# Transformer block: gated feed-forwards, convolution mixer, two attentions, gMLP, output norm

A Trainium2 kernel in raw Bass, and a series of changes to it. Each change is traced through the code, then its result is given.

The kernel runs three feed-forward phases, a convolution and attention mixer, a 16-head attention called fox with a gMLP branch, and a last gated layer, on 512 tokens of 1024 features. Most matmuls, through `mm3`, use operands split into a high and a low part and sum three products in PSUM, mostly in banks that rotate through `k.banks`; `token_chunks` and the chunk functions issue them and defer the evacuation through `k.pending`. Each engine is a `Queue` with one semaphore, each DMA stream a `Slot`, and `after` waits for the tokens that earlier instructions returned. SBUF is placed by hand: `place` lays out the permanent buffers, and each phase overlays its own from `k.h_at` or `k.arena`, ordered behind the earlier owners by tokens such as `att` and `k.arena_free`.

## The inputs

The reference program's inputs, by name, type and shape:

~~~text
x: float32 [1, 512, 1024]
c: float32 [1, 1024]
w_ada: float32 [1, 1024, 9216]
b_ada: float32 [1, 9216]
norm1_g: float32 [1, 1024]
ffn1_w_gu: float32 [1, 1024, 5632]
ffn1_w_down: float32 [1, 2816, 1024]
norm2_g: float32 [1, 1024]
w_mix_in: float32 [1, 1024, 5120]
b_merge: float32 [1, 2, 1024]
conv_w: float32 [1, 3, 512]
w_conv_out: float32 [1, 512, 1024]
w_attn_out: float32 [1, 512, 1024]
w_out: float32 [1, 1024, 1024]
norm3_g: float32 [1, 1024]
ffn2_w_gu: float32 [1, 1024, 5632]
ffn2_w_down: float32 [1, 2816, 1024]
final_g: float32 [1024]
p_2: float32 [1, 1, 512, 256]
norm_mix_g_2: float32 [1, 1024]
w_in_2: float32 [1, 1024, 7184]
b_f_2: float32 [1, 16]
gmlp_ln_g_2: float32 [1, 1024]
gmlp_ln_b_2: float32 [1, 1024]
gmlp_w_s_2: float32 [1, 8, 128, 128]
gmlp_b_s_2: float32 [1, 8, 128]
w_branch_a_2: float32 [1, 1024, 1024]
w_branch_b_2: float32 [1, 1024, 1024]
w_out_2: float32 [1, 1024, 1024]
norm_ffn_g_2: float32 [1, 1024]
w_up_2: float32 [1, 1024, 5632]
conv_w_2: float32 [1, 3, 5632]
conv_b_2: float32 [1, 5632]
w_down_2: float32 [1, 2816, 1024]
norm_ple_g_2: float32 [1, 1024]
w_ple_2: float32 [1, 256, 1024]
w_ple_gate_2: float32 [1, 1024, 1024]
norm_final_g_2: float32 [1024]
~~~

## The kernel

This version passes the check below. Parts that the changes do not touch are left out, as marked.

~~~python
from contextlib import ExitStack
import numpy as np
import concourse.bass as bass
import concourse.mybir as mybir
F32 = mybir.dt.float32
F32R = mybir.dt.float32r
BF16 = mybir.dt.bfloat16
OP = mybir.AluOpType
FN = mybir.ActivationFunctionType
AX = mybir.AxisListType
D = 1024
S = 512
FF = 2816
KD = D // 128
NF = FF // 128
EPS = 1e-6
FAR = -1e30
PARTS = [(0, 8), (8, 8), (16, 6)]
COLS = {}
NCOLS = 0
for _name, _n in [("c", 8), ("b_ada", 72), ("norm1_g", 8), ("norm2_g", 8), ("norm3_g", 8),
                  ("final_g", 8), ("b_merge", 16), ("conv_w", 12), ("norm_mix_g", 8),
                  ("norm_ffn_g", 8), ("norm_ple_g", 8), ("norm_final_g", 8),
                  ("conv_w_2", 132), ("conv_b_2", 44), ("b_f", 1)]:
    COLS[_name] = (NCOLS, _n)
    NCOLS += _n
SHIFT1, SCALE1, GATE1, SHIFT2, SCALE2, GATE2, SHIFT3, SCALE3, GATE3 = range(9)
MOD_ORDER = [SCALE1, SHIFT1, GATE1, SCALE2, SHIFT2, GATE2, SCALE3, SHIFT3, GATE3]
OFF = [0, 512, 1024, 896]
WID = [512, 384, 256, 128]
def _flat(tokens):
    if tokens is None:
        return
    if isinstance(tokens, list):
        for t in tokens:
            yield from _flat(t)
    else:
        yield tokens
class Queue:
    def __init__(self, nc, engine, name):
        self.engine = engine
        self.sem = nc.alloc_semaphore(name)
        self.n = 0
        self.seen = {}
    def after(self, *tokens):
        need = {}
        for t in _flat(list(tokens)):
            need[t[0]] = max(need.get(t[0], 0), t[1])
        for source, value in need.items():
            if self.seen.get(source, 0) < value:
                self.engine.wait_ge(source.sem, value)
                self.seen[source] = value
        return self.engine
    def count(self, instruction):
        instruction.then_inc(self.sem, 1)
        self.n += 1
        return (self, self.n)
class Slot:
    def __init__(self, nc, name):
        self.sem = nc.alloc_semaphore(name)
        self.n = 0
    def move(self, queue, out, in_, *tokens):
        queue.after(*tokens).dma_start(out, in_).then_inc(self.sem, 16)
        self.n += 16
        return (self, self.n)
class Ring:
    def __init__(self, nc, name, n, dma=False, free=None):
        self.n = n
        self.at = 0
        self.free = [free] * n
        self.held = [None] * n
        self.slots = [Slot(nc, f"{name}{i}") for i in range(n)] if dma else None
    def next(self):
        i = self.at % self.n
        assert self.held[i] is None or self.free[i] is not self.held[i]
        self.held[i] = self.free[i] = list(_flat(self.free[i]))
        self.at += 1
        return i
class Split:
    def __init__(self, hi, lo, n, read=None):
        self.hi, self.lo = hi, lo
        self.ready = [None] * n
        self.read = read
class K:
    pass
class Weights:
    NRAW, NSPLIT, AHEAD = 4, 3, 2
    def __init__(self, k, order):
        self.k, self.order = k, order
        self.slots = [Slot(k.nc, f"w{i}") for i in range(self.NRAW)]
        n = len(order)
        self.loaded = [None] * n
# ... lines 93 to 95 left out
    def load(self):
        c = self.next_load
        if c == len(self.order):
            return
        self.next_load += 1
        ap, width = self.order[c][1:]
        i = c % self.NRAW
        free = self.ready[c - self.NRAW] if c >= self.NRAW else None
        self.loaded[c] = self.slots[i].move(self.k.sync, self.k.WRAW[:, i, :width], ap, free)
    def split(self):
        k, c = self.k, self.next_split
# ... lines 107 to 127 left out
    def parts(self, c):
        j = c % self.NSPLIT
        return self.k.WH[:, j, :], self.k.WL[:, j, :]
def mm3(k, out, w, x, start, stop):
    (wh, wl), (xh, xl) = w, x
    mm = k.pe.engine.matmul
    mm(out, wh, xh, start=start, stop=False, skip_group_check=True)
    mm(out, wh, xl, start=False, stop=False, skip_group_check=True)
    return mm(out, wl, xh, start=False, stop=stop, skip_group_check=True)
def take_bank(k):
    b = k.banks[k.bank_at % len(k.banks)]
    k.bank_at += 1
    if b in k.busy:
        flush(k)
    assert b not in k.busy
    k.busy.add(b)
    return b
def give_bank(k, b, *tokens):
    k.busy.discard(b)
    k.free[b] = list(tokens)
def flush(k):
    pending, k.pending = k.pending, []
    for f in pending:
        f()
def defer(k, *fs):
    flush(k)
    k.pending = list(fs)
def run_hook(k):
    if k.hooks:
        f = k.hooks.pop(0)
        if f:
            f()
def feature_chunk(k, tag, src, n, evac, base=0):
# ... lines 161 to 172 left out
    run_hook(k)
    defer(k, lambda: evac(b, t))
def feature_pair(k, tags, src, n, evacs):
    c0 = k.W.get(tags[0])
# ... lines 177 to 190 left out
    k.W.used[c1] = src.read = t1
    defer(k, lambda: evacs[0](b0, t0), lambda: evacs[1](b1, t1))
def narrow_chunk(k, tag, src, n, per, evac, m0):
    c = k.W.get(tag)
# ... lines 195 to 207 left out
    k.W.used[c] = src.read = t
    defer(k, *[lambda a=a: evac(*a) for a in todo])
def token_chunks(k, tags, src, evac):
    banks = [take_bank(k) for _ in range(4)]
    for q, tag in enumerate(tags):
        c = k.W.get(tag)
        k.pe.after(k.W.ready[c])
        wh, wl = k.W.parts(c)
        tokens = []
        for e in range(2):
            i = 2 * q + e
            k.pe.after(src.ready[i])
            w = wh[:, e * 512:(e + 1) * 512], wl[:, e * 512:(e + 1) * 512]
            for tb, b in enumerate(banks):
                if i == 0:
                    k.pe.after(k.free[b])
                cut = slice(tb * 128, (tb + 1) * 128)
                last = mm3(k, k.P[:, b, :], (src.hi[:, i, cut], src.lo[:, i, cut]), w,
                           i == 0, i == KD - 1)
                if i == KD - 1 or (e == 1 and tb == 3):
                    tokens.append(k.pe.count(last))
        k.W.used[c] = src.read = tokens[-1]
        run_hook(k)
        if q < 3:
            defer(k)
    defer(k, *[lambda tb=tb: evac(tb, banks[tb], tokens[tb]) for tb in range(4)])
def split_tile(k, dst, i, src, *tokens):
    hi, lo = dst.hi[:, i, :], dst.lo[:, i, :]
    t = k.act.count(k.act.after(dst.read, *tokens).activation(hi, src, FN.Copy))
    dst.ready[i] = k.dve.count(k.dve.after(t, dst.read, *tokens).tensor_tensor(
        lo, src, hi.bitcast(F32), OP.subtract))
    return dst.ready[i]
def col(k, name, i=0):
    c = COLS[name][0] + i
    return k.COLS[:, c:c + 1]
class Modulation:
    NSLOT = 6
    def __init__(self, k):
        self.k = k
        self.slots = [Slot(k.nc, f"ada{i}") for i in range(self.NSLOT)]
        self.n = 9 * KD
        self.loaded = [None] * self.n
# ... lines 250 to 253 left out
    def load(self):
        i = self.next_load
        if i == self.n:
            return
        self.next_load += 1
        v, kk = MOD_ORDER[i // KD], i % KD
        free = self.added[i - self.NSLOT] if i >= self.NSLOT else None
        self.loaded[i] = self.slots[i % self.NSLOT].move(
            self.k.sync, self.k.ADA[:, i % self.NSLOT, :],
            self.k.w_ada[kk * 128:(kk + 1) * 128, v * D:(v + 1) * D], free)
    def step(self):
# ... lines 265 to 299 left out
    def col(self, v, m):
        return self.k.MOD[:, v * KD + m:v * KD + m + 1]
# ... lines 302 to 311 left out
def column_sums(k, acc):
    for tb in range(4):
        last = k.pe.after(k.sq[acc], k.small_free).matmul(
            k.P[:, 7, 4 * acc + tb:4 * acc + tb + 1], k.SQ[:, acc, tb * 128:(tb + 1) * 128],
            k.ONE[:, 0:1], start=True, stop=True, skip_group_check=True)
    k.sq_free[acc] = k.pe.count(last)
    return k.sq_free[acc]
def power(k, out, in_, token):
    return k.pool.count(k.pool.after(token).tensor_tensor(out, in_, k.NEGHALF[:, :], OP.pow))
def spread(k, bank, r, token):
    for tb in range(4):
        last = k.pe.after(token, k.free[bank]).matmul(
            k.P[:, bank, tb * 128:(tb + 1) * 128], r[:, tb:tb + 1].to_broadcast([128, 128]),
            k.IDF[:, :], start=tb == 0, stop=tb == 3, skip_group_check=True)
    return k.pe.count(last)
# ... lines 327 to 333 left out
def row_to_sbuf(k, bank, dst, token, free):
    t = k.act.count(k.act.after(token, free).activation(dst, k.P[:, bank, :], FN.Copy))
    k.free[bank] = t
    return t
def modulated(k, src, src_ready, scale, shift):
    row = spread(k, 6, k.R, k.r_ready)
    k.r_free = row
    U = k.U
# ... lines 342 to 354 left out
def scaled_split(k, m, src, gain, token):
    U = k.U
# ... lines 357 to 361 left out
def store_tmp(k, i, out, token):
    t = k.tmp.slots[i].move(k.sync, out, k.TMP[:, i, :], token)
    k.tmp.free[i] = t
    return t
def load_tmp(k, in_, token):
    i = k.tmp.next()
    return i, k.tmp.slots[i].move(k.sync, k.TMP[:, i, :], in_, token, k.tmp.free[i])
def feed_forward(k, name, pair_evacs, down_evac, first=True, tick=None):
    A = k.A
    j = 0
    for p, (f0, nf) in enumerate(PARTS):
        for f in range(f0, f0 + nf):
# ... lines 374 to 381 left out
            if tick:
                tick()
        flush(k)
        for m in range(KD):
            feature_chunk(k, (name, "down", p, m), A, nf,
                          lambda b, t, m=m: down_evac(p, m, b, t))
            if tick:
                tick()
        flush(k)
def swiglu_evacs(k):
    def evacs(f, slot):
        s = k.sil.next()
        def gate(b, t):
            t = k.act.count(k.act.after(t, k.sil.free[s]).activation(
                k.SIL[:, s, :], k.P[:, b, :], FN.Silu))
            give_bank(k, b, t)
            k.sil_ready = t
        def up(b, t):
            t = k.dve.count(k.dve.after(t, k.sil_ready).tensor_tensor(
                k.SIL[:, s, :], k.P[:, b, :], k.SIL[:, s, :], OP.mult))
            give_bank(k, b, t)
            k.sil.free[s] = split_tile(k, k.A, slot, k.SIL[:, s, :], t)
# ... lines 404 to 407 left out
    def add(tag, ap, width=1024):
        order.append((tag, ap, width))
# ... lines 410 to 487 left out
def place(k):
    nc = k.nc
    base = 16512
    top = 229344
    state = {"at": base}
    def put(name, shape, dt, size=4, at=None):
        width = size
        for n in shape[1:]:
            width *= n
        width = (width + 31) // 32 * 32
        if at is None:
            at = state["at"]
            state["at"] += width
        assert at + width <= top, (name, at + width - top)
        return nc.alloc_sbuf_tensor_at(name, shape, dt, offset=at)
    k.put = put
    k.U = Split(put("UH", [128, KD, S], F32R), put("UL", [128, KD, S], F32R), KD)
    k.WRAW = put("WRAW", [128, Weights.NRAW, D], F32)
    k.WH = put("WH", [128, Weights.NSPLIT, D], F32R)
    k.WL = put("WL", [128, Weights.NSPLIT, D], F32R)
    k.COLS = put("COLS", [128, NCOLS], F32)
    k.MOD = put("MOD", [128, 72], F32)
    k.FGM = put("FGM", [128, KD], F32)
    k.CA = put("CA", [128, KD], F32)
    k.ONE = put("ONE", [128, 8], F32)
    k.NEGHALF = put("NEGHALF", [128, 4], F32)
    k.V = put("V", [128, 16], F32)
    k.R = put("R", [128, 16], F32)
    k.IDF = put("IDF", [128, 128], F32)
    k.IDB = put("IDB", [128, 128], BF16, 2)
    k.MASK1 = put("MASK1", [128, 128], BF16, 2)
    k.MASK2 = put("MASK2", [128, 128], BF16, 2)
    k.NTRI = put("NTRI", [128, 128], F32)
    k.NTRIR = put("NTRIR", [128, 128], F32R)
    k.NONE = put("NONE", [128, 128], F32)
    k.NONER = put("NONER", [128, 128], F32R)
    k.PICK = put("PICK", [128, 16], F32R)
    k.NMAX = put("NMAX", [128, 2, 4], F32)
    k.SUM = put("SUM", [128, 2, 4], F32)
    k.ST = put("ST", [128, 4, 12], F32)
    k.MV = put("MV", [128, 4, 4], F32)
    k.RR = put("RR", [128, S], F32)
    k.SQ = put("SQ", [128, 2, S], F32)
    k.TMP = put("TMP", [128, 4, S], F32)
    k.H = put("H", [128, KD, S], F32)
    k.h_at = state["at"] - KD * S * 4
    k.arena = state["at"]
    k.top = top
def phase(k, at):
    state = {"at": at}
    def put(name, shape, dt, size=4):
        where = state["at"]
        width = size
        for n in shape[1:]:
            width *= n
        state["at"] += (width + 31) // 32 * 32
        return k.put(name, shape, dt, size, at=where)
    put.state = state
    return put
def constants(k):
    pool, dve = k.pool, k.dve
    def select(out, in_, op, fill, base, cols, cm, *tokens):
        return pool.count(pool.after(*tokens).affine_select(
            out=out, in_=in_, compare_op=op, fill=fill, base=base, pattern=[[cols, 128]],
            channel_multiplier=cm))
    e = pool.engine
    pool.count(e.memset(k.ONE[:, :], 1.0))
    pool.count(e.memset(k.NEGHALF[:, :], -0.5))
    pool.count(e.memset(k.NONE[:, :], -1.0))
    pool.count(e.memset(k.IDF[:, :], 1.0))
    pool.count(e.memset(k.TMP[:, 1, 0:128], 0.0))
    t = pool.count(e.memset(k.V[:, :], 1.0))
    k.ones = t
    k.idf = select(k.IDF[:, :], k.IDF[:, :], OP.is_equal, 0.0, 0, 1, -1, t)
    k.ntri = select(k.NTRI[:, :], k.NONE[:, :], OP.is_ge, 0.0, 0, -1, 1, t)
    m1 = select(k.TMP[:, 0, 0:128], k.TMP[:, 1, 0:128], OP.is_gt, FAR, 0, 1, -1, t)
    m2 = select(k.TMP[:, 2, 0:128], k.TMP[:, 1, 0:128], OP.is_ge, FAR, 0, -1, 1, t)
    c = dve.count(dve.after(k.idf).tensor_copy(k.IDB[:, :], k.IDF[:, :]))
    dve.count(dve.after(m1).tensor_copy(k.MASK1[:, :], k.TMP[:, 0, 0:128]))
    c = dve.count(dve.after(m2).tensor_copy(k.MASK2[:, :], k.TMP[:, 2, 0:128]))
    k.tmp.free[0] = k.tmp.free[1] = k.tmp.free[2] = c
    dve.count(dve.after(k.ntri).tensor_copy(k.NTRIR[:, :], k.NTRI[:, :]))
    dve.count(dve.engine.tensor_copy(k.NONER[:, :], k.NONE[:, :]))
    t = dve.count(dve.engine.memset(k.PICK[:, :].bitcast(F32), 0.0))
    for g in range(4):
        t = dve.count(dve.after(t).tensor_copy(k.PICK[32 * g:32 * g + 16, :],
                                               k.IDF[32 * g:32 * g + 16, 32 * g:32 * g + 16]))
    k.consts = t
def program(nc, a, out):
    k = K()
    k.nc = nc
    k.pe = Queue(nc, nc.tensor, "pe")
    k.act = Queue(nc, nc.scalar, "act")
    k.dve = Queue(nc, nc.vector, "dve")
    k.pool = Queue(nc, nc.gpsimd, "pool")
    k.sync = Queue(nc, nc.sync, "sync")
    k.a = a
    k.w_ada = a["w_ada"]
    place(k)
    k.P = nc.alloc_psum_tensor("P", [128, 8, 512], F32)
    k.banks, k.bank_at, k.busy, k.free = [0, 1, 2, 3, 4, 5], 0, set(), [None] * 8
    k.pending, k.hooks = [], []
    k.rr_read = None
    k.small_free = k.v_free = k.r_free = None
    k.sq, k.sq_free = [None, None], [None, None]
    k.tmp = Ring(nc, "tmp", 4, dma=True)
    k.W = Weights(k, weight_order(a))
    k.stores = []
    k.scratch = {n: nc.dram_tensor("scratch_" + n, (KD, 128, S), F32, kind="Internal").ap()
                 for n in ("ple", "h", "gb1", "gb2", "ga2", "zu2")}
    k.kept = {}
    k.mods = Modulation(k)
    first_feed_forward(k)
    mixer(k)
    second_feed_forward(k)
    fox(k)
    third_feed_forward(k)
    last_layer(k, out)
def first_feed_forward(k):
    nc, a, act, dve, pe, mods = k.nc, k.a, k.act, k.dve, k.pe, k.mods
    put = phase(k, k.arena)
    AH, AL = put("AH1", [128, 8, S], F32R), put("AL1", [128, 8, S], F32R)
    k.A = Split(AH, AL, 8)
    k.SIL = put("SIL1", [128, 2, S], F32)
    k.ADA = put("ADA", [128, Modulation.NSLOT, D], F32)
    k.ACC = put("ACC", [128, 2, D], F32)
    PT = put("PT", [128, 2, S], F32)
    k.sil = Ring(nc, "sil", 2)
    k.cols_ready = Slot(nc, "cols").move(k.sync, k.COLS[:, :], a["cols"])
    c0 = COLS["c"][0]
    k.c_ready = act.count(act.after(k.cols_ready).activation(
        k.CA[:, :], k.COLS[:, c0:c0 + KD], FN.Silu))
    xs = []
    for q in range(2):
        xs += [Slot(nc, f"x{q}").move(k.sync, k.H[:, 4 * q:4 * q + 4, :],
                                      a["x"][:, 4 * q:4 * q + 4, :])] * 4
    for i in range(Modulation.NSLOT):
        mods.load()
    constants(k)
    p_in = Slot(nc, "p").move(k.sync, PT[:, :, :], a["p"])
    for i in range(Weights.NRAW):
        k.W.load()
    for m in range(KD):
        mods.step()
        add_square(k, m, k.H[:, m, :], xs[m])
    k.r_ready = None
    inverse_rms(k)
    for i in range(2):
        split_tile(k, k.A, i, PT[:, i, :], p_in)
    def ple_evac(m, b, t):
        i = k.tmp.next()
        t = act.count(act.after(t, k.tmp.free[i]).activation(k.TMP[:, i, :], k.P[:, b, :],
                                                            FN.Copy))
        give_bank(k, b, t)
        k.kept["ple", m] = store_tmp(k, i, k.scratch["ple"][m], t)
    mods.finish(0)
    for q in range(2):
        narrow_chunk(k, ("ple", q), k.A, 2, 4, ple_evac, 4 * q)
        for i in range(4):
            mods.step()
    flush(k)
    mods.finish(1)
    g = COLS["final_g"][0]
# ... lines 651 to 656 left out
    def tick():
        mods.step()
        k.ticks += 1
        if k.done < 9 and mods.at >= (k.done + 1) * KD + 1 or (mods.at == mods.n and k.done < 9):
            mods.finish(k.done)
            k.done += 1
    k.h_ready = list(xs)
    def down(p, m, b, t):
        h = k.H[:, m, :]
        t = dve.count(dve.after(t, k.h_ready[m], mods.ready[GATE1]).scalar_tensor_tensor(
            h, k.P[:, b, :], mods.col(GATE1, m), h, OP.mult, OP.add))
        give_bank(k, b, t)
        k.h_ready[m] = t
        if p == 2:
            add_square(k, m, h, t)
            k.kept["h", m] = Slot(nc, f"h{m}").move(k.sync, k.scratch["h"][m], h, t)
    feed_forward(k, "ffn1", swiglu_evacs(k), down, tick=tick)
    assert k.done == 9 and mods.at == mods.n
def mixer(k):
    nc, a, act, dve, pe, mods = k.nc, k.a, k.act, k.dve, k.pe, k.mods
    inverse_rms(k)
    modulated(k, k.H, k.h_ready, SCALE2, SHIFT2)
    h_gone = [k.kept["h", m] for m in range(KD)] + [k.U.ready[KD - 1]]
    arena_free = [k.A.read, k.U.ready[KD - 1]]
    put = phase(k, k.h_at)
    GA = put("GA", [128, KD, S], F32)
    O = Split(put("OH", [128, 4, S], F32R), put("OL", [128, 4, S], F32R), 4)
    C = Split(put("CH", [128, 4, S], F32R), put("CL", [128, 4, S], F32R), 4, arena_free)
    VH, VL = put("VH", [128, 4, 512], F32R), put("VL", [128, 4, 512], F32R)
    V3 = put("V3", [128, 512], F32)
    QK = [Split(put(n + "H", [128, 2, S], F32R), put(n + "L", [128, 2, S], F32R), 2)
          for n in ("Q", "K")]
    T3 = [put(n + "3", [128, 2, 128], F32) for n in ("Q", "K")]
    T = put("T", [128, 1280], F32)
    SH, SL = put("SH", [128, 1280], F32R), put("SL", [128, 1280], F32R)
    CV = put("CV", [128, S + 2], F32)
    CX = put("CX", [128, S], F32)
    v_ready = [None] * 4
    def v_evac(tb, b, t):
# ... lines 696 to 702 left out
        v_ready[tb] = t
    token_chunks(k, [("mix v", q) for q in range(4)], k.U, v_evac)
    def gb_evac(m, b, t):
        i = k.tmp.next()
        t = act.count(act.after(t, k.tmp.free[i]).activation(
            k.TMP[:, i, :], k.P[:, b, :], FN.Sigmoid, bias=col(k, "b_merge", 8 + m)))
        give_bank(k, b, t)
        k.kept["gb1", m] = store_tmp(k, i, k.scratch["gb1"][m], t)
    ga_ready = [None] * KD
    def ga_evac(m, b, t):
        t = act.count(act.after(t, h_gone).activation(
            GA[:, m, :], k.P[:, b, :], FN.Sigmoid, bias=col(k, "b_merge", m)))
        give_bank(k, b, t)
        ga_ready[m] = t
    for m in range(KD):
        feature_chunk(k, ("mix gb", m), k.U, KD, lambda b, t, m=m: gb_evac(m, b, t))
    for m in range(KD):
        feature_chunk(k, ("mix ga", m), k.U, KD, lambda b, t, m=m: ga_evac(m, b, t))
    head_read = [None] * 8
    qk_ready = [[None] * 2, [None] * 2]
    def qk_evac(which, p, b, t):
        src, s = k.P[:, b, :], p % 2
        scale = 0.125 if which == 0 else 1.0
        X = QK[which]
# ... lines 727 to 734 left out
        qk_ready[which][s] = [t, th2]
    feature_chunk(k, ("mix q", 0), k.U, KD, lambda b, t: qk_evac(0, 0, b, t))
    feature_chunk(k, ("mix k", 0), k.U, KD, lambda b, t: qk_evac(1, 0, b, t))
    flush(k)
    k.banks, k.bank_at = [0, 1, 5, 6], 0
    nc.scalar.preload_act_table_set("natural_log_exp_and_others")
    pad = dve.count(dve.after(arena_free).memset(CV[:, 0:2], 0.0))
    conv = {"x": None, "v": None, "free": pad}
    def cx_evac(m, b, t):
        t = act.count(act.after(t, conv["v"], arena_free).activation(CX[:, :], k.P[:, b, :],
                                                                      FN.Copy))
        give_bank(k, b, t)
        conv["x"] = t
    def cc_evac(m, b, t):
        t = dve.count(dve.after(t, conv["x"], conv["free"]).tensor_tensor(
            CV[:, 2:S + 2], k.P[:, b, :], CX[:, :], OP.mult))
        give_bank(k, b, t)
        conv["v"] = t
# ... lines 753 to 764 left out
    def co_evac(m, b, t):
        t = dve.count(dve.after(t, ga_ready[m]).tensor_tensor(
            GA[:, m, :], GA[:, m, :], k.P[:, b, :], OP.mult))
        give_bank(k, b, t)
        ga_ready[m] = t
    evacs = {"cx": cx_evac, "cc": cc_evac, "cb": cb_evac,
             "q": lambda m, b, t: qk_evac(0, m, b, t), "k": lambda m, b, t: qk_evac(1, m, b, t)}
    fillers = mixer_fillers()
    def fill(n=1):
        for _ in range(n):
            kind, m = fillers.pop(0)
            if kind == "co":
                if m == 0:
                    flush(k)
                narrow_chunk(k, ("mix conv out", m), C, 4, 2, co_evac, 2 * m)
            else:
                feature_chunk(k, ("mix " + kind, m), k.U, KD,
                              lambda b, t, e=evacs[kind], m=m: e(m, b, t))
    zfree = [k.free[2], k.free[3], k.free[4]]
    Z = k.P[:, 2:5, :].rearrange("p b c -> p (b c)")[:, 0:1280]
    state = {"z": zfree, "o": k.free[7], "small": k.small_free, "t": arena_free,
             "s": arena_free}
    for h in range(8):
        p, s, rb = h // 2, (h // 2) % 2, 64 * (h % 2)
        rows = slice(rb, rb + 64)
        Q, KK = QK
# ... lines 791 to 856 left out
    assert not fillers
    flush(k)
    k.free[7] = state["o"]
    for b in (2, 3, 4):
# ... lines 861 to 864 left out
    M = k.U
# ... lines 866 to 893 left out
HEAD_FILL = [3, 3, 3, 2, 3, 2, 3, 3]
def second_feed_forward(k):
    nc, a, act, dve, pe, mods = k.nc, k.a, k.act, k.dve, k.pe, k.mods
    put = phase(k, k.arena)
    AH, AL = put("AH2", [128, 8, S], F32R), put("AL2", [128, 8, S], F32R)
    k.A = Split(AH, AL, 8, k.arena_free)
    k.SIL = put("SIL2", [128, 2, S], F32)
    k.sil = Ring(nc, "silb", 2, free=k.arena_free)
    inverse_rms(k)
    modulated(k, k.H, k.h_ready, SCALE3, SHIFT3)
    def down(p, m, b, t):
        h = k.H[:, m, :]
        t = dve.count(dve.after(t, k.h_ready[m]).scalar_tensor_tensor(
            h, k.P[:, b, :], mods.col(GATE3, m), h, OP.mult, OP.add))
        give_bank(k, b, t)
        k.h_ready[m] = t
        if p == 2:
            k.u_made = scaled_split(k, m, h, k.FGM[:, m:m + 1], t)
            add_square(k, m, h, t)
            add_square(k, m, h, t, acc=1, scale=col(k, "final_g", m))
    feed_forward(k, "ffn2", swiglu_evacs(k), down)
def fox(k):
    nc, a, act, dve, pe, pool = k.nc, k.a, k.act, k.dve, k.pe, k.pool
    ffn_done = [k.A.read, (act, act.n), (dve, dve.n)]
    put = phase(k, k.h_at)
    O = Split(put("O2H", [128, KD, S], F32R), put("O2L", [128, KD, S], F32R), KD)
    VH, VL = put("V2H", [128, 4, D], F32R), put("V2L", [128, 4, D], F32R)
    V3 = put("V23", [128, D], F32)
    QK = [Split(put(n + "2H", [128, 2, S], F32R), put(n + "2L", [128, 2, S], F32R), 2)
          for n in ("Q", "K")]
    T3 = [put(n + "23", [128, 2, 128], F32) for n in ("Q", "K")]
    T = put("T2", [128, 1280], F32)
    PH, PL = put("PH", [128, 1280], F32R), put("PL", [128, 1280], F32R)
    NCX = put("NCX", [128, S], F32R)
    U = k.U
    v_ready = [[None] * 4, [None] * 4]
    X = {}
# ... lines 931 to 948 left out
    def residual():
        X["row1"] = spread(k, 6, k.R[:, 0:4], X["r1"])
        for m in range(KD):
            i = k.tmp.next()
            t = dve.count(dve.after(X["row1"], k.h_ready[m], k.tmp.free[i]).scalar_tensor_tensor(
                k.TMP[:, i, :], k.H[:, m, :], col(k, "final_g", m), k.P[:, 6, :],
                OP.mult, OP.mult))
# ... lines 956 to 958 left out
    def row():
        row = k.r_free = spread(k, 6, k.R[:, 4:8], X["r"])
        X["row"] = row_to_sbuf(k, 6, k.RR[:, :], row, None)
    def v_evac(half, tb, b, t):
        src, hi = k.P[:, b, :], VH[:, tb, half * 512:(half + 1) * 512]
        lo = VL[:, tb, half * 512:(half + 1) * 512]
        r = k.R[:, 4 + tb:5 + tb]
        free = [X["h gone"], ffn_done]
        th = act.count(act.after(t, X["r"], free).activation(hi, src, FN.Copy, scale=r))
        if tb == 3:
            th = act.count(act.after(t, X["r"], free).activation(
                V3[:, half * 512:(half + 1) * 512], src, FN.Copy, scale=r))
        t = dve.count(dve.after(t, th, X["r"], free).scalar_tensor_tensor(
            lo, src, r, hi.bitcast(F32), OP.mult, OP.subtract))
        give_bank(k, b, t)
        v_ready[half][tb] = t
    def v_chunks(half):
        tags = [("fox v", half, q) for q in range(4)]
        token_chunks(k, tags, U, lambda tb, b, t: v_evac(half, tb, b, t))
    k.hooks = [None, row_factors, residual, row]
    v_chunks(0)
# ... lines 980 to 1003 left out
    def qk_evac(which, p, b, t):
        i = k.tmp.next()
        src, s = k.TMP[:, i, :], p % 2
        Y = QK[which]
# ... lines 1008 to 1021 left out
    feature_chunk(k, ("fox f",), U, KD, f_evac)
    feature_chunk(k, ("fox q", 0), U, KD, lambda b, t: qk_evac(0, 0, b, t))
    feature_chunk(k, ("fox k", 0), U, KD, lambda b, t: qk_evac(1, 0, b, t))
    flush(k)
    k.banks, k.bank_at = [0, 1], 0
    def raw_evac(kind, m, b, t):
# ... lines 1028 to 1034 left out
    def fill(n=1):
        for _ in range(n):
# ... lines 1037 to 1039 left out
            if kind in ("q", "k"):
                ev = lambda b, t, w=int(kind == "k"), m=m: qk_evac(w, m, b, t)
            else:
                ev = lambda b, t, kind=kind, m=m: raw_evac(kind, m, b, t)
            feature_chunk(k, ("fox " + kind, m), U, KD, ev)
    Z = k.P[:, 2:5, :].rearrange("p b c -> p (b c)")[:, 0:1280]
# ... lines 1046 to 1049 left out
    def scores(h):
        p, s, rb = h // 2, (h // 2) % 2, 64 * (h % 2)
        rows = slice(rb, rb + 64)
        Q, KK = QK
# ... lines 1054 to 1072 left out
    def soft(h):
# ... lines 1074 to 1076 left out
        for i in (3, 2, 1, 0):
# ... lines 1078 to 1084 left out
            t = dve.count(dve.after(t).reciprocal(sm, sm))
            tokens.append(pool.count(pool.after(t).tensor_scalar(x, x, sm, 0.0, OP.mult,
                                                                 OP.add)))
        st["z"] = zr
# ... lines 1089 to 1098 left out
        def split(bank, c0, n, t):
            src = k.P[:, bank, 0:n]
            th = act.count(act.after(t, st["p"]).activation(PH[:, c0:c0 + n], src, FN.Copy))
            td = dve.count(dve.after(t, th, st["p"]).tensor_tensor(
                PL[:, c0:c0 + n], src, PH[:, c0:c0 + n].bitcast(F32), OP.subtract))
            return td
# ... lines 1105 to 1115 left out
    def values(h):
        p, rb = h // 2, 64 * (h % 2)
        rows = slice(rb, rb + 64)
        half = p // 4
        pe.after(st["split"], v_ready[half], st["o"])
        cut = slice(128 * p, 128 * (p + 1))
        ob = k.P[:, 7, :]
# ... lines 1123 to 1127 left out
        st["p"] = to
        hi, lo = O.hi[rows, p, :], O.lo[rows, p, :]
        th = act.count(act.after(to, X["h gone"]).activation(hi, k.P[rows, 7, :], FN.Copy))
        t = dve.count(dve.after(to, th, X["h gone"]).tensor_tensor(
            lo, k.P[rows, 7, :], hi.bitcast(F32), OP.subtract))
        st["o"] = t
        O.ready[p] = t
    counts = []
    for p in range(1, 8):
        counts += [3, 2] if p % 3 else [2, 2]
    counts += [3, 2]
    for h in range(16):
        scores(h)
        fill()
        soft(h)
        if h:
            values(h - 1)
        fill(counts[h] - 1)
        transposes(h)
    fill(len(fillers))
    values(15)
    flush(k)
    for b in (2, 3, 4):
        k.free[b] = st["z"]
    k.free[5] = k.free[6] = st["pt"]
    k.free[7] = k.small_free = st["o"]
    k.banks, k.bank_at = [0, 1, 2, 3, 4, 5], 0
    att = [st["p"], st["t"], head_read[15], (act, act.n), (dve, dve.n)]
    put = phase(k, k.h_at + 2 * KD * S * 4)
    ZV = put("ZV", [128, 4, D], F32)
    WS = put("WS", [128, 8, 128], F32)
    BS = put("BS", [128, 8, 128], F32)
    ZU = put("ZU", [128, KD, S], F32)
    MB = put("MB", [128, KD, S], F32)
    LG, LB = MB[:, 0:2, :].rearrange("p a b -> p (a b)"), MB[:, 2:4, :].rearrange(
        "p a b -> p (a b)")
    ST, MV = k.ST, k.MV
    def load(name, out, in_, *tokens):
        return Slot(nc, name).move(k.sync, out, in_, *tokens)
    ws = load("ws", WS[:, :, :], a["w_s"], att)
    bs = load("bs", BS[:, :, :].rearrange("p a b -> p (a b)"), a["b_s"].partition_broadcast(128),
              att)
    lg = load("lg", LG, a["ln_g"].partition_broadcast(128), att)
    lb = load("lb", LB, a["ln_b"].partition_broadcast(128), att)
    zu = [load(f"zu{m}", ZU[:, m, :], k.scratch["zu2"][m], att, k.kept["zu", m])
          for m in range(KD)]
    ws = dve.count(dve.after(ws).memset(WS[64:128, :, 0:64], 0.0))
    zv_ready = [None] * 4
    stats = [[], [], [], []]
    def zv_evac(half, tb, b, t):
        z = ZV[:, tb, half * 512:(half + 1) * 512]
        t = act.count(act.after(t, att).activation(z, k.P[:, b, :], FN.Gelu_apprx_tanh,
                                                  scale=k.R[:, 4 + tb:5 + tb]))
        give_bank(k, b, t)
        t = dve.count(dve.after(t, att).bn_stats(ST[:, tb, half * 6:half * 6 + 6], z))
        stats[tb].append(t)
        if half == 1:
            t = dve.count(dve.after(stats[tb]).bn_aggr(MV[:, tb, 0:2], ST[:, tb, :]))
            t = dve.count(dve.after(t).tensor_scalar(MV[:, tb, 2:3], MV[:, tb, 1:2], EPS, None,
                                                     OP.add))
            t = pool.count(pool.after(t).tensor_tensor(MV[:, tb, 3:4], MV[:, tb, 2:3],
                                                       k.NEGHALF[:, 0:1], OP.pow))
            z = ZV[:, tb, :]
            t = dve.count(dve.after(t).tensor_scalar(z, z, MV[:, tb, 0:1], MV[:, tb, 3:4],
                                                     OP.subtract, OP.mult))
            t = pool.count(pool.after(t, lg).tensor_tensor(z, z, LG, OP.mult))
            t = pool.count(pool.after(t, lb).tensor_tensor(z, z, LB, OP.add))
            zv_ready[tb] = t
    for half in range(2):
        tags = [("gmlp v", half, q) for q in range(4)]
        token_chunks(k, tags, U, lambda tb, b, t, half=half: zv_evac(half, tb, b, t))
        if half == 0:
            for m in range(KD):
                zu[m] = act.count(act.after(zu[m]).activation(ZU[:, m, :], ZU[:, m, :],
                                                             FN.Gelu_apprx_tanh))
    flush(k)
    gates = {}
    def fetch(kind, m):
        if m < KD:
            gates[kind, m] = load_tmp(k, k.scratch[kind + "2"][m], k.kept[kind, m])
    def gate(kind, m):
        i, t = gates[kind, m]
        return i, act.count(act.after(t).activation(k.TMP[:, i, :], k.TMP[:, i, :], FN.Sigmoid))
    G = Split(U.hi, U.lo, KD, U.read)
    def mix(g):
        b = take_bank(k)
        pe.after(k.free[b], ws)
        for n in range(4):
            last = pe.after(zv_ready[n]).matmul(
                k.P[:, b, n * 128:(n + 1) * 128], ZV[:, n, g * 128:(g + 1) * 128], WS[:, g, :],
                start=n == 0, stop=n == 3, skip_group_check=True)
        t = X["mixed"] = pe.count(last)
        def evac():
            x = ZU[:, g, :]
            i = k.tmp.next()
            y = k.TMP[:, i, :]
            bias = BS[:, g, :].unsqueeze(1).to_broadcast([128, 4, 128])
            t1 = dve.count(dve.after(t, bs, k.tmp.free[i]).tensor_tensor(
                y.rearrange("p (n t) -> p n t", n=4),
                k.P[:, b, :].rearrange("p (n t) -> p n t", n=4), bias, OP.add))
            give_bank(k, b, t1)
            t1 = dve.count(dve.after(t1, zu[g]).tensor_tensor(y, y, x, OP.mult))
            k.tmp.free[i] = split_tile(k, G, g, y, t1)
        return evac
    mb_ready = [None] * KD
    def b_evac(m, b, t):
        i, tg = gate("gb", m)
# ... lines 1235 to 1241 left out
    for m in range(KD):
        feature_chunk(k, ("branch b", m), O, KD, lambda b, t, m=m: b_evac(m, b, t))
        f = mix(m)
        k.pending.append(f)
    flush(k)
    M = Split(O.hi, O.lo, KD, O.read)
    fetch("ga", 0)
# ... lines 1249 to 1258 left out
    for m in range(KD):
        feature_chunk(k, ("branch a", m), G, KD, lambda b, t, m=m: a_evac(m, b, t))
    flush(k)
    k.U.read = G.read
    k.U.read = G.read
# ... lines 1264 to 1266 left out
    for m in range(KD):
        k.h_ready[m] = Slot(nc, f"xb{m}").move(k.sync, k.H[:, m, :], k.scratch["h"][m],
                                               X["mixed"], k.kept["x", m])
    def out(m, b, t):
        x = k.H[:, m, :]
        t = dve.count(dve.after(t, k.h_ready[m]).tensor_tensor(x, x, k.P[:, b, :], OP.add))
        give_bank(k, b, t)
        k.h_ready[m] = [t, scaled_split(k, m, x, col(k, "norm_ffn_g", m), t)]
        add_square(k, m, x, t)
    for m in range(KD):
        feature_chunk(k, ("fox out", m), M, KD, lambda b, t, m=m: out(m, b, t))
    flush(k)
    k.arena_free = [M.read, mb_ready]
def row_hooks(k):
    def sums():
        inverse_rms(k)
    def row():
        k.r_free = spread(k, 6, k.R, k.r_ready)
        k.row = row_to_sbuf(k, 6, k.RR[:, :], k.r_free, k.rr_read)
    k.hooks = [sums, row]
def third_feed_forward(k):
    nc, a, act, dve, pe, pool = k.nc, k.a, k.act, k.dve, k.pe, k.pool
    k.A = Split(k.put("A3H", [128, 8, S], F32R, at=k.h_at),
                k.put("A3L", [128, 8, S], F32R, at=k.h_at + 8 * S * 4), 8, k.arena_free)
    put = phase(k, k.arena)
    NZ, NY = 2, 4
    ZP = put("ZP", [128, NZ, S + 2], F32)
    Y = put("Y", [128, NY, S], F32)
    zr = Ring(nc, "zp", NZ)
    yr = Ring(nc, "y", NY, free=k.arena_free)
    for i in range(NZ):
        zr.free[i] = dve.count(dve.after(k.arena_free).memset(ZP[:, i, 0:2], 0.0))
    row_hooks(k)
    def conv(f, b, t):
        i, j = zr.next(), yr.next()
        y = Y[:, j, :]
        t = k.rr_read = dve.count(dve.after(t, k.row, zr.free[i]).tensor_tensor(
            ZP[:, i, 2:S + 2], k.P[:, b, :], k.RR[:, :], OP.mult))
        give_bank(k, b, t)
        t1 = act.count(act.after(t, yr.free[j]).activation(
            y, ZP[:, i, 2:S + 2], FN.Identity, scale=col(k, "conv_w_2", 2 * 2 * NF + f),
            bias=col(k, "conv_b_2", f)))
        t1 = dve.count(dve.after(t1, t).scalar_tensor_tensor(
            y, ZP[:, i, 1:S + 1], col(k, "conv_w_2", 2 * NF + f), y, OP.mult, OP.add))
        t1 = dve.count(dve.after(t1).scalar_tensor_tensor(
            y, ZP[:, i, 0:S], col(k, "conv_w_2", f), y, OP.mult, OP.add))
        zr.free[i] = [t, t1]
        return j, t1
    def evacs(f, slot):
        state = {}
        def gate(b, t):
            j, t = conv(f, b, t)
            y = Y[:, j, :]
            state["gate"] = j, act.count(act.after(t).activation(y, y, FN.Gelu_apprx_tanh))
        def up(b, t):
            j, t = conv(NF + f, b, t)
            i, tg = state["gate"]
            y = Y[:, j, :]
            t = yr.free[i] = pool.count(pool.after(t, tg).tensor_tensor(
                y, Y[:, i, :], y, OP.mult))
            hi, lo = k.A.hi[:, slot, :], k.A.lo[:, slot, :]
            t1 = act.count(act.after(t, k.A.read).activation(hi, y, FN.Copy))
            k.A.ready[slot] = yr.free[j] = pool.count(pool.after(t1, k.A.read).tensor_tensor(
                lo, y, hi.bitcast(F32), OP.subtract))
        return gate, up
    def down(p, m, b, t):
        x = k.H[:, m, :]
        t = dve.count(dve.after(t, k.h_ready[m]).tensor_tensor(x, x, k.P[:, b, :], OP.add))
        give_bank(k, b, t)
        k.h_ready[m] = t
        if p == 2:
            k.h_ready[m] = [t, scaled_split(k, m, x, col(k, "norm_ple_g", m), t)]
            add_square(k, m, x, t)
    feed_forward(k, "ffn3", evacs, down, first=False)
def last_layer(k, out):
    nc, a, act, dve, pe, pool = k.nc, k.a, k.act, k.dve, k.pe, k.pool
    row_hooks(k)
    ple = {}
    def fetch(m):
        if m < KD:
            ple[m] = load_tmp(k, k.scratch["ple"][m], k.kept["ple", m])
    put = phase(k, k.arena)
    E = put("E", [128, 4, S], F32)
    er = Ring(nc, "e", 4, free=[k.A.read, (dve, dve.n), (pool, pool.n)])
    def gate(m, b, t):
        i, tp = ple[m]
        j = er.next()
        e, x = E[:, j, :], k.H[:, m, :]
        t = k.rr_read = dve.count(dve.after(t, k.row, er.free[j]).tensor_tensor(
            e, k.P[:, b, :], k.RR[:, :], OP.mult))
        give_bank(k, b, t)
        t = act.count(act.after(t).activation(e, e, FN.Sigmoid))
        t = k.tmp.free[i] = dve.count(dve.after(t, tp).tensor_tensor(e, e, k.TMP[:, i, :],
                                                                    OP.mult))
        t = er.free[j] = dve.count(dve.after(t, k.h_ready[m]).tensor_tensor(x, x, e, OP.add))
        k.h_ready[m] = t
        add_square(k, m, x, t)
        fetch(m + 2)
    fetch(0)
    fetch(1)
    for m in range(KD):
        feature_chunk(k, ("ple gate", m), k.U, KD, lambda b, t, m=m: gate(m, b, t))
    flush(k)
    inverse_rms(k)
    row = spread(k, 6, k.R, k.r_ready)
    for m in range(KD):
        j = er.next()
        t = dve.count(dve.after(row, k.h_ready[m], er.free[j]).scalar_tensor_tensor(
            E[:, j, :], k.H[:, m, :], col(k, "norm_final_g", m), k.P[:, 6, :],
            OP.mult, OP.mult))
        er.free[j] = Slot(nc, f"out{m}").move(k.sync, out[m * 128:(m + 1) * 128, :],
                                              E[:, j, :], t)
        k.stores.append(er.free[j])
    k.sync.after(k.stores)
def layout(v):
    def packed(w):
        k, n = w.shape
        return np.ascontiguousarray(
            w.reshape(k // 128, 128, n // 128, 128).transpose(2, 1, 0, 3)).reshape(
                n // 128, 128, k)
    def packed_narrow(w, per):
        k, n = w.shape
        t = w.reshape(k // 128, 128, n // 128 // per, per, 128).transpose(2, 1, 3, 0, 4)
        return np.ascontiguousarray(t).reshape(n // 128 // per, 128, per * k)
    def packed_rows(w):
        k, n = w.shape
        t = w.reshape(k // 256, 2, 128, n // 512, 512).transpose(3, 0, 2, 1, 4)
        return np.ascontiguousarray(t).reshape(n // 512 * (k // 256), 128, 1024)
    def feature(x):
        return np.ascontiguousarray(x.T.reshape(x.shape[1] // 128, 128, x.shape[0]).transpose(
            1, 0, 2))
# ... lines 1398 to 1442 left out
def kernel(**inputs):
# ... lines 1444 to 1447 left out
    a = {n: nc.dram_tensor(n, v.shape, mybir.dt.from_np(v.dtype), kind="ExternalInput").ap()
         for n, v in arrays.items()}
    out = nc.dram_tensor("out", (D, S), F32, kind="ExternalOutput").ap()
    program(nc, a, out)
    r = run_bass_kernel_spmd(nc, [arrays], core_ids=[0])
    return np.ascontiguousarray(np.asarray(r.results[0]["out"]).T)[None]
~~~

## The check

Each version is built for the chip and then run in the instruction-level simulator with its race detector on. The run must end, and the outputs must be finite and agree with the reference within bounds. A version can fail by a data race (a PSUM bank conflict among them), a semaphore race, a deadlock, NaN or inf, wrong values, a read of memory that it has not written, or a refusal by the build. The simulator fills memory that was never written with NaN and refuses most reads of bytes that still belong to an earlier tile.

## Change 1, to the kernel above

~~~diff
--- before.py
+++ after.py
@@ -15,6 +15,7 @@
 NF = FF // 128
 EPS = 1e-6
 FAR = -1e30
+STOP = 0
 PARTS = [(0, 8), (8, 8), (16, 6)]
 COLS = {}
 NCOLS = 0
@@ -573,7 +574,7 @@
         t = dve.count(dve.after(t).tensor_copy(k.PICK[32 * g:32 * g + 16, :],
                                                k.IDF[32 * g:32 * g + 16, 32 * g:32 * g + 16]))
     k.consts = t
-def program(nc, a, out):
+def program(nc, a, out, dump=None):
     k = K()
     k.nc = nc
     k.pe = Queue(nc, nc.tensor, "pe")
@@ -583,6 +584,7 @@
     k.sync = Queue(nc, nc.sync, "sync")
     k.a = a
     k.w_ada = a["w_ada"]
+    k.dump = dump
     place(k)
     k.P = nc.alloc_psum_tensor("P", [128, 8, 512], F32)
     k.banks, k.bank_at, k.busy, k.free = [0, 1, 2, 3, 4, 5], 0, set(), [None] * 8
@@ -596,13 +598,27 @@
     k.scratch = {n: nc.dram_tensor("scratch_" + n, (KD, 128, S), F32, kind="Internal").ap()
                  for n in ("ple", "h", "gb1", "gb2", "ga2", "zu2")}
     k.kept = {}
+    k.stop = STOP
     k.mods = Modulation(k)
     first_feed_forward(k)
+    if k.stop == 1:
+        return finish_debug(k, out)
     mixer(k)
+    if k.stop == 2:
+        return finish_debug(k, out)
     second_feed_forward(k)
+    if k.stop == 3:
+        return finish_debug(k, out)
     fox(k)
+    if k.stop == 4:
+        return finish_debug(k, out)
     third_feed_forward(k)
     last_layer(k, out)
+def finish_debug(k, out):
+    flush(k)
+    s = Slot(k.nc, "dbg")
+    t = s.move(k.sync, out.rearrange("(m p) t -> p m t", p=128), k.H[:, :, :], k.h_ready)
+    k.sync.after(t)
 def first_feed_forward(k):
     nc, a, act, dve, pe, mods = k.nc, k.a, k.act, k.dve, k.pe, k.mods
     put = phase(k, k.arena)
@@ -1161,7 +1177,8 @@
     MB = put("MB", [128, KD, S], F32)
     LG, LB = MB[:, 0:2, :].rearrange("p a b -> p (a b)"), MB[:, 2:4, :].rearrange(
         "p a b -> p (a b)")
-    ST, MV = k.ST, k.MV
+    ST = put("ST", [128, 4, 12], F32)
+    MV = put("MV", [128, 4, 4], F32)
     def load(name, out, in_, *tokens):
         return Slot(nc, name).move(k.sync, out, in_, *tokens)
     ws = load("ws", WS[:, :, :], a["w_s"], att)
~~~

The change adds early exits selected by `STOP`, a `finish_debug` function and a `dump` argument, and makes `fox` allocate `ST` and `MV` after `MB` instead of using `k.ST` and `k.MV`. Two things are to be checked: whether the tokens in `att` cover every earlier use of the bytes that `ST` and `MV` now occupy, and whether both new buffers end at or below `k.top`.

In `fox` the first phase puts `T2` at bytes 88064 to 93184 from `k.h_at`. The second starts at 32768, and `ZV` to `MB` take 57344, so `ST` is at 90112 to 90304 and `MV` ends at 90368, both inside `T2`. `att`, built after `values(15)`, holds `st["t"]` and `st["p"]`, and its `(act, act.n)` and `(dve, dve.n)` cover every act and dve instruction counted by then. The pool's softmax products are what `split` copies once transposed, so they precede counted copies. `bn_stats` waits for `att` and for a gelu behind a "gmlp v" matmul; the Trainium skill's TensorE page says matmuls complete in program order, so PE reads of `T` have ended. Two `bn_stats` fill columns 0 to 5 and 6 to 11, so `bn_aggr` reads only bytes written as `ST`.

`place` counts from 16512 and gives `k.h_at` 110240. `MV` then ends at 200608, below `top = 229344`, so the assert in `put` holds. `STOP = 0` skips every early exit.

Verdict: it passes the check.

Result: the version passed the check.

## Change 2, to the kernel above

~~~diff
--- before.py
+++ after.py
@@ -1195,7 +1195,7 @@
             zv_ready[tb] = t
     for half in range(2):
         tags = [("gmlp v", half, q) for q in range(4)]
-        token_chunks(k, tags, U, lambda tb, b, t, half=half: zv_evac(half, tb, b, t))
+        token_chunks(k, tags, U, lambda tb, b, t: zv_evac(half, tb, b, t))
         if half == 0:
             for m in range(KD):
                 zu[m] = act.count(act.after(zu[m]).activation(ZU[:, m, :], ZU[:, m, :],
~~~

The change drops the default argument `half=half` from the lambda that `fox` passes to `token_chunks` for the "gmlp v" chunks, so the lambda takes `half` from the enclosing function. Two things are to be checked: whether `half` still names the chunk's own half whenever a deferred `zv_evac` runs, and whether both halves of `ST[:, tb, :]` are written before `bn_aggr` reads them.

After attention, `k.banks, k.bank_at = [0, 1, 2, 3, 4, 5], 0` stands, so `token_chunks` for half 0 takes banks 0 to 3 and ends by leaving four evacuations in `k.pending`. The loop then sets `half` to 1 and calls `token_chunks` again. It takes banks 4 and 5; the third `take_bank` meets bank 0 in `k.busy` and calls `flush(k)`. Only now do the half-0 evacuations run. Their `lambda tb, b, t: zv_evac(half, tb, b, t)` looks `half` up when called, so each receives 1.

For `tb` 0, `bn_stats` therefore writes `ST[:, 0, 6:12]`. The test `if half == 1` is true, so `bn_aggr` follows at once behind a single token in `stats[0]` and reads all 12 columns. All eight `zv_evac` calls name columns 6 to 11, and `ST` is `k.ST`, with bytes of its own. Columns 0 to 5 are read without having been written. `ZV[:, 0, 0:512]` is unwritten as well, but the `tensor_scalar` that reads it comes after `bn_aggr`.

Verdict: it reads memory that it has not written, or goes out of bounds.

Result: the version read memory that it had not written, or went out of bounds.

~~~text
RuntimeError: Attempt to read data for sbuf tensor ST_73 (id: 30) accessed memory that's partially uninitialized
~~~

## Change 3, on top of change 1

~~~diff
--- before.py
+++ after.py
@@ -584,7 +584,6 @@
     k.sync = Queue(nc, nc.sync, "sync")
     k.a = a
     k.w_ada = a["w_ada"]
-    k.dump = dump
     place(k)
     k.P = nc.alloc_psum_tensor("P", [128, 8, 512], F32)
     k.banks, k.bank_at, k.busy, k.free = [0, 1, 2, 3, 4, 5], 0, set(), [None] * 8
@@ -1177,8 +1176,7 @@
     MB = put("MB", [128, KD, S], F32)
     LG, LB = MB[:, 0:2, :].rearrange("p a b -> p (a b)"), MB[:, 2:4, :].rearrange(
         "p a b -> p (a b)")
-    ST = put("ST", [128, 4, 12], F32)
-    MV = put("MV", [128, 4, 4], F32)
+    ST, MV = k.ST, k.MV
     def load(name, out, in_, *tokens):
         return Slot(nc, name).move(k.sync, out, in_, *tokens)
     ws = load("ws", WS[:, :, :], a["w_s"], att)
~~~

The change removes the assignment `k.dump = dump` from `program`, leaving the argument in place, and points `ST` and `MV` in `fox` back to `k.ST` and `k.MV`. Two things are to be checked: whether no remaining code reads `k.dump`, and whether `k.ST` and `k.MV` have bytes of their own that no other live buffer shares while `zv_evac` uses them.

The version it starts from introduced `k.dump` by the one line removed here, and its other added lines do not read it: `finish_debug` uses `k.sync`, `k.H` and `k.h_ready`. The rest is the kernel above, where `class K` is only `pass` and no `dump` argument exists, so a read of it would already raise an error there. The call `program(nc, a, out)` is served by `dump=None`. Nothing needs the attribute.

In `place`, `state["at"]` reaches 95648 after `SUM`. `k.ST` takes 192 bytes to 95840, `k.MV` takes 64 to 95904, and `RR` starts there. The overlays of `phase` begin at `k.h_at`, 110240, or higher, so they never touch these bytes. In `zv_evac` the bound `half=half` makes two `bn_stats` fill columns 0 to 5 and 6 to 11, and `bn_aggr` waits for both through `stats[tb]`. The `tensor_scalar` fills column 2 of `MV`, the pool's `OP.pow` waits for it and fills column 3, and the normalising dve instruction waits for that pool token. Every read finds its own data.

Verdict: it passes the check.

Result: the version passed the check.

## Change 4, on top of change 1

~~~diff
--- before.py
+++ after.py
@@ -525,8 +525,6 @@
     k.PICK = put("PICK", [128, 16], F32R)
     k.NMAX = put("NMAX", [128, 2, 4], F32)
     k.SUM = put("SUM", [128, 2, 4], F32)
-    k.ST = put("ST", [128, 4, 12], F32)
-    k.MV = put("MV", [128, 4, 4], F32)
     k.RR = put("RR", [128, S], F32)
     k.SQ = put("SQ", [128, 2, S], F32)
     k.TMP = put("TMP", [128, 4, S], F32)
@@ -1212,7 +1210,7 @@
             zv_ready[tb] = t
     for half in range(2):
         tags = [("gmlp v", half, q) for q in range(4)]
-        token_chunks(k, tags, U, lambda tb, b, t, half=half: zv_evac(half, tb, b, t))
+        token_chunks(k, tags, U, lambda tb, b, t: zv_evac(half, tb, b, t))
         if half == 0:
             for m in range(KD):
                 zu[m] = act.count(act.after(zu[m]).activation(ZU[:, m, :], ZU[:, m, :],
~~~

The change removes the allocations of `k.ST` and `k.MV` from `place`, which shifts the later buffers down, and drops `half=half` from the lambda passed to `token_chunks` for the "gmlp v" chunks. Two things are to be checked: whether every deferred `zv_evac` sees the `half` of its own chunk, and whether all remaining uses of `ST` and `MV` refer to the buffers allocated in `fox`.

`token_chunks` for half 0 starts at `k.bank_at` 0, takes banks 0 to 3, and its last `defer` only stores four evacuations. The loop sets `half` to 1 and calls again: banks 4 and 5 are free, then `take_bank` finds bank 0 in `k.busy` and flushes. The lambda reads `half` from `fox` at that moment, so the half-0 evacuations run as half 1. For `tb` 0, `bn_stats` writes `ST[:, 0, 6:12]`; `if half == 1` holds, and `bn_aggr` reads `ST[:, 0, :]`, all 12 columns, with one token in `stats[0]`.

`ST` and `MV` in `zv_evac` are the buffers that `fox` puts after `MB`. Removing 192 + 64 bytes from `place` lowers `k.h_at` by 256, but both phases of `fox` count from it. `T2` still spans 88064 to 93184 from there and `ST` still starts at 90112, inside it. The names are therefore right, yet columns 0 to 5 were last written as `T2`. `bn_aggr` reads bytes that belong to the earlier tile and is refused; on a chip the attention data would enter the mean and variance.

Verdict: it reads memory that it has not written, or goes out of bounds.

Result: the version read memory that it had not written, or went out of bounds.

~~~text
RuntimeError: Attempt to read data for sbuf tensor ST_12243 (id: 82) accessed memory that's potentially conflicting with
  - T2_8793 (line 503, 
~~~
